# A change to a kernel

A Trainium2 kernel in Tile. Each change is traced through the code before it is run; then its result is given, and at the end why.

## The inputs

From the reference program:

~~~python
D_MODEL = 1024
BATCH = 1
SEQ = 512
DEPTH = 2
CHUNK = 64
N_MIXERS = 2
N_CONV_LAYERS = (DEPTH + 1) // 2
N_SSD_LAYERS = DEPTH // 2
N_MOD = 6
EPS = 1e-6
SC_WIDTH = 3
M_EXPAND = 2
M_D_INNER = M_EXPAND * D_MODEL
M_HEAD_DIM = 64
M_N_HEADS = M_D_INNER // M_HEAD_DIM
M_N_GROUPS = 8
M_HEADS_PER_GROUP = M_N_HEADS // M_N_GROUPS
M_D_STATE = 128
M_CONV_WIDTH = 4
M_CONV_DIM = M_D_INNER + 2 * M_N_GROUPS * M_D_STATE
M_IN_DIM = M_D_INNER + M_CONV_DIM + M_N_HEADS
SSD_CHUNK = CHUNK
D_FF = -(-8 * D_MODEL // (3 * 256)) * 256
kernel_name = "hybrid_shortconv_ssd_streaming_trunk"
_drawn_inputs = setup_inputs
def setup_inputs(seed: int = 0) -> dict:
    key = jax.random.key(seed)
    ks = jax.random.split(key, 20)
    f32 = jnp.float32
    nrm = lambda k, shape, scale: jax.random.normal(k, shape, f32) * scale
    dt_init = jnp.exp(jax.random.uniform(ks[11], (N_SSD_LAYERS, M_N_HEADS), f32,
                                         np.log(1e-3), np.log(1e-1)))
    return {
        "x": nrm(ks[0], (BATCH, SEQ, D_MODEL), 1.0),
        "c": nrm(ks[1], (BATCH, D_MODEL), 1.0),
        "ada_w": nrm(ks[2], (D_MODEL, DEPTH * N_MOD * D_MODEL), 0.5 * D_MODEL ** -0.5),
        "ada_b": nrm(ks[3], (DEPTH * N_MOD * D_MODEL,), 0.02),
        "norm_g": 1.0 + nrm(ks[4], (DEPTH, 4, D_MODEL), 0.02),
        "a_w_in": nrm(ks[5], (N_CONV_LAYERS, D_MODEL, 3 * D_MODEL), D_MODEL ** -0.5),
        "a_conv_w": nrm(ks[6], (N_CONV_LAYERS, SC_WIDTH, D_MODEL), SC_WIDTH ** -0.5),
        "a_w_out": nrm(ks[7], (N_CONV_LAYERS, D_MODEL, D_MODEL), D_MODEL ** -0.5),
        "m_w_in": nrm(ks[8], (N_SSD_LAYERS, D_MODEL, M_IN_DIM), D_MODEL ** -0.5),
        "m_conv_w": nrm(ks[9], (N_SSD_LAYERS, M_CONV_WIDTH, M_CONV_DIM), M_CONV_WIDTH ** -0.5),
        "m_conv_b": nrm(ks[10], (N_SSD_LAYERS, M_CONV_DIM), 0.02),
        "m_dt_bias": dt_init + jnp.log(-jnp.expm1(-dt_init)),
        "m_a_log": jnp.log(jax.random.uniform(ks[12], (N_SSD_LAYERS, M_N_HEADS), f32, 1.0, 16.0)),
        "m_d": 1.0 + nrm(ks[13], (N_SSD_LAYERS, M_N_HEADS), 0.1),
        "m_norm_g": 1.0 + nrm(ks[14], (N_SSD_LAYERS, M_D_INNER), 0.02),
        "m_w_out": nrm(ks[15], (N_SSD_LAYERS, M_D_INNER, D_MODEL), M_D_INNER ** -0.5),
        "f_w_in": nrm(ks[16], (DEPTH, D_MODEL, 2 * D_FF), D_MODEL ** -0.5),
        "f_w_out": nrm(ks[17], (DEPTH, D_FF, D_MODEL), D_FF ** -0.5),
    }
def setup_inputs(seed=0):
    import zlib
    import numpy as np
    out = dict(_drawn_inputs(seed))
    spreads = {}
    factors = {'norm_g': 2.715, 'm_conv_b': 8.0, 'm_d': 28.264, 'm_norm_g': 42.831}
    for name, (base, spread) in spreads.items():
        noise = np.random.default_rng([zlib.crc32(name.encode()), seed]).standard_normal(out[name].shape)
        drawn = base * np.exp(spread * noise) if base else spread * noise
        out[name] = __import__('jax').numpy.asarray(drawn.astype(out[name].dtype))
    for name, factor in factors.items():
        out[name] = (out[name] * factor).astype(out[name].dtype)
    return out
~~~

## The kernel

This version passes the check below. Parts that the changes do not touch are left out, as marked.

~~~python
from contextlib import ExitStack
import concourse.bass as bass
import concourse.tile as tile
from concourse import mybir
from concourse.masks import make_identity, make_upper_triangular
from concourse._compat import with_exitstack
F32 = mybir.dt.float32
F32R = mybir.dt.float32r
AF = mybir.ActivationFunctionType
ALU = mybir.AluOpType
AX = mybir.AxisListType
PSUM = bass.MemoryType.PSUM
DRAM = bass.MemoryType.DRAM
P = 128
T = 512
D = 1024
KD = D // P
DFF = 2816
NF = DFF // P
DIN = 2048
NH = 32
# ... lines 22 to 26 left out
HALVES = (slice(0, 256), slice(256, 512))
FULL = slice(0, 512)
MUL, ADD, SUB = ALU.mult, ALU.add, ALU.subtract
NS = 16
PRODUCTS = (("A", "b11", "a11"), ("B", "b21", "a12"), ("C", "b22", "a12"), ("D", "b12", "s1"),
# ... lines 32 to 39 left out
):
    nc = tc.nc
    dma = nc.sync.dma_start
    dma_s = nc.scalar.dma_start
    act, dve, pe, pool = nc.scalar, nc.vector, nc.tensor, nc.gpsimd
    consts = ctx.enter_context(tc.tile_pool(name="consts", bufs=1))
# ... lines 46 to 48 left out
    wst_p = ctx.enter_context(tc.tile_pool(name="wst", bufs=2))
    whl_p = ctx.enter_context(tc.tile_pool(name="whl", bufs=4))
    hp = ctx.enter_context(tc.tile_pool(name="hp", bufs=1))
    def mm_ps(name):
        return ps.tile([P, T], F32, tag="mm", name=name, bufs=4)
    def aux_ps(name, shape=(P, T)):
        return ps.tile(list(shape), F32, tag="aux", name=name, bufs=4)
    def t2(name):
        return tmp.tile([P, T], F32, tag="t2", name=name, bufs=4)
    ident = consts.tile([P, P], F32, name="ident")
# ... lines 59 to 79 left out
    def turned(rws, cls, n):
        pt = aux_ps("ptr")
        pe.transpose(pt[:, :n], rws[:n, :], ident[:n, :n])
        dve.tensor_copy(cls, pt[:, :n])
    def other_vectors(stage):
# ... lines 85 to 90 left out
        yield
        dve.tensor_copy(d_rows, d16.unsqueeze(2).to_broadcast([16, 2, HD]))
        yield
# ... lines 94 to 97 left out
        yield
    mods = consts.tile([P, 96], F32, name="mods")
    acol = consts.tile([P, 32], F32, name="acol")
    gcol = consts.tile([P, 32], F32, name="gcol")
    xt = [hp.tile([P, D], F32, name=f"x{t}", tag=f"x{t}") for t in range(4)]
    def ada_madd(acc, w, k):
        if k == 0:
            dve.tensor_scalar(acc, w, csil[:, 0:1], None, MUL)
# ... lines 106 to 111 stand in the diff
        q = col0 // P
        pt = bank("ada_ps")
        pe.matmul(pt[:, :32], four, part, start=True, stop=True)
        yield
        for b in range(4):
            r = slice(b * 32, (b + 1) * 32)
            dve.tensor_tensor(mods[r, q:q + KD], pt[r, :32].rearrange("p (q b) -> p q b", b=4)[:, :, b],
                              adab[r, q:q + KD], ADD)
        s, r = divmod(q, 24)
        kind = r // 8
        if kind == 1:
            dve.scalar_tensor_tensor(acol[:, s * 8:s * 8 + KD], mods[:, q:q + KD], 1.0, ncol(s, 0, 0, KD), ADD, MUL)
        elif kind == 2:
            dve.tensor_mul(gcol[:, s * 8:s * 8 + KD], mods[:, q:q + KD], ncol(s, 1, 0, KD))
        yield
# ... lines 127 to 130 left out
    def ada_stage(j0, n, stage):
        res = []
        for b in range(2):
            c0 = b * D + j0 * P
# ... lines 135 to 142 left out
    def ada_first(j, i, staged, cpad):
        acc = ada_p[0].tile([P, 2, P], F32, tag="acc", name="ada0", bufs=2)
# ... lines 145 to 162 left out
        sums = small(2)
# ... lines 164 to 171 left out
    def load_w(srcs, nk=KD, k0=0, later=None):
        st = wst_p.tile([P, 8, 256], F32, tag="wst", name="wst")
        o = 0
        for m, c0, n in srcs:
# ... lines 176 to 189 left out
    def load_wo(m, hf, k0, nk, later=None, stage=None):
        src = m[k0 * P:(k0 + nk) * P, hf * T:(hf + 1) * T].rearrange("(k p) f -> p k f", p=P)
        if stage is None:
            st = wst_p.tile([P, 4, T], F32, tag="wst", name="wsto")
# ... lines 194 to 208 left out
    def load_lead(srcs, tile4, later=None):
        st = wst_p.tile([P, 8, 256], F32, tag="wst", name="wst")
        o = 0
        for m, c0, n in srcs:
# ... lines 213 to 221 left out
                def op(w=w, src=st[:, 4 * i:4 * i + 4, b * P:(b + 1) * P]):
                    split_w(src, w, 4)
# ... lines 224 to 238 left out
    def k_outer(pss, ws, h, sl, order=tuple(range(KD))):
# ... lines 240 to 242 left out
    def in_chunk(w, h):
        pst = mm_ps("ip")
        mm_chunk(pst, w, h)
        return pst
# ... lines 247 to 254 left out
    def put_gates(s, bank=aux_ps):
        pt = bank("ggp")
        pe.transpose(pt[:KD, :P], gcol[:, s * KD:(s + 1) * KD], ident)
        yield
        gr = tmp.tile([KD, P], F32, tag="gr", name="gr", bufs=1)
        dve.tensor_copy(gr, pt[:KD, :P])
        dma(gate_d[s], gr)
        yield
# ... lines 263 to 270 left out
        def value():
            us.append(t2("u")[:, :n])
            dve.tensor_scalar(us[0], src, acol[:, s * 8 + j:s * 8 + j + 1], mods[:, q:q + 1], MUL, ADD)
# ... lines 274 to 294 left out
""".split()
    LATE = 3
    def out_begin(s, w, get_act, K, gg, xn_tile, first, lead, after, stage=None, ys=None, held=None):
# ... lines 298 to 300 left out
        def mm_tiles(hf, ks, tiles, get=get_act):
# ... lines 302 to 367 left out
                dve.scalar_tensor_tensor(xt[t][:, c], self.yg[hf, t], self.st[t]["s1"], xt[t][:, c], MUL, ADD)
# ... lines 369 to 373 left out
                    dve.scalar_tensor_tensor(xt[3][:, c], self.yg[1, 3][:, q], self.st[3]["s1"], xt[3][:, c], MUL, ADD)
# ... lines 375 to 416 left out
            def hi(self, hi, j):
                act.copy(self.h[j][:, 0, HALVES[hi]], self.u[hi, j])
            def lo(self, hi, j):
                sl = HALVES[hi]
                dve.tensor_tensor(self.h[j][:, 1, sl], self.u[hi, j], self.h[j][:, 0, sl].bitcast(F32), SUB)
# ... lines 422 to 430 left out
            def rest(self, i):
                for kk in range(2, KD):
                    mm3(self.acc[i][:, HALVES[1]], self.ws[i], kk, self.h[kk], HALVES[1], False, kk == KD - 1)
# ... lines 434 to 457 left out
    def out_finish(parts, *ready):
        first, second, finish = parts
        for part in (first, second):
# ... lines 461 to 466 left out
    class Units:
        FACTORS = {"P1": ("X", 0, "A"), "P2": ("X", 4, "B"), "P3": ("S", 0, "C"), "P4": ("Z", 4, "A"),
# ... lines 469 to 474 left out
        def cols(self, u, f, kh=None):
            c0 = u % 2 * DFF + (4 + u // 2 * 2 + f) * P
            rows = slice(0, D) if kh is None else slice(kh * T, (kh + 1) * T)
            return self.w1[rows, c0:c0 + P].rearrange("(k p) f -> p k f", p=P)
        def fetch(self, u):
            st, sg = wst_p.tile([P, 16, P], F32, tag="wst", name="wsu"), self.sums_w[:, u % 2]
            self.staged[u] = st, sg
            if u < self.count:
                dma(sg[:, 0], self.cols(u, 1, 0))
                dma(sg[:, 1], self.cols(u, 1, 1))
            if u:
                dma(st[:, 8:12, :], self.cols(u - 1, 1, 0))
            dma(st[:, 0:8, :], self.cols(u, 0))
            if u:
                dma(st[:, 12:16, :], self.cols(u - 1, 1, 1))
            if u < self.count:
                add_(flat2(sg[:, 0]), flat2(sg[:, 1]))
            if u:
                add_(flat2(st[:, 8:12, :]), flat2(self.staged[u - 1][0][:, 0:4, :]))
# ... lines 494 to 497 left out
        def split_x(self, u):
            self.split("X", u, whole(), self.staged[u][0][:, 0:8, :])
        def split_y(self, u):
            self.split("Y", u, whole(), self.staged[u][1].rearrange("p s k f -> p (s k) f"))
        def split_z(self, u):
            self.split("Z", u, whole(), self.staged[u + 1][0][:, 8:16, :])
        def split_s(self, u):
            self.split("S", u, self.s_tile(u), self.staged[u][0][:, 4:8, :])
        def sum_y(self, u):
            st, sg = self.staged[u]
            dve.tensor_add(sg[:, 1], sg[:, 0], st[:, 0:4, :])
        def sum_s(self, u):
            st, sg = self.staged[u]
            dve.tensor_add(st[:, 4:8, :], sg[:, 1], st[:, 4:8, :])
# ... lines 512 to 518 left out
        def product(self, u, q):
            kind, k0, r = self.FACTORS[q]
            if q in self.FIRST:
                self.banks[r, u] = (aux_ps if r == "B" else mm_ps)(f"s{r}")
            dst, w = self.banks[r, u][:, HALVES[0]], self.wts[kind, u]
            for k in range(4):
                for i, (wl, al) in enumerate(((0, 0), (0, 1), (1, 0))):
                    pe.matmul(dst, w[:, wl, k0 + k, :], self.moving(q, k, al), skip_group_check=True,
                              start=q in self.FIRST and k == 0 and i == 0, stop=k == 3 and i == 2)
# ... lines 528 to 531 left out
        def keep(self, u, r, f, part):
            act.copy(self.out_of(u, f)[:, part], self.banks[r, u][:, HALVES[0]])
        def c11(self, u):
            o, lo = self.out_of(u, 0), HALVES[0]
            dve.tensor_add(o[:, lo], self.banks["B", u][:, lo], o[:, lo])
        def c12(self, u):
            o, f, (lo, hi) = self.out_of(u, 0), 4 + u // 2 * 2, HALVES
            dve.tensor_add(o[:, hi], self.banks["C", u][:, lo], o[:, hi])
            if u % 2:
                dve.tensor_mul(o, o, self.gates[f])
            else:
                self.gates[f] = o
                act.activation(o, o, AF.Silu)
        def c22(self, u):
            o, (lo, hi) = self.out_of(u, 1), HALVES
            dve.scalar_tensor_tensor(o[:, hi], self.banks["A", u][:, lo], -1.0, o[:, hi], MUL, SUB)
            if u % 2 == 0:
                act.activation(o[:, hi], o[:, hi], AF.Silu)
        def c21(self, u):
            o, f, lo = self.out_of(u, 1), 5 + u // 2 * 2, HALVES[0]
            act.activation(o[:, lo], self.banks["A", u][:, lo], AF.Copy if u % 2 else AF.Silu, scale=-1.0)
            if u % 2:
                dve.tensor_mul(o, o, self.gates[f])
                self.raw_done(f)
            else:
                self.gates[f] = o
    class Values:
# ... lines 559 to 561 left out
        def value(self, j):
            dst = self.va[:, j, :] if j < 4 else self.vb[j // 2 - 2][:, j % 2, :]
            dve.tensor_add(dst, self.h[j][:, 0, :].bitcast(F32), self.h[j][:, 1, :].bitcast(F32))
        def dst(self, i, ks=slice(0, 4)):
            return [self.tq[i // 2][:, i % 2, hl, ks, :] for hl in range(2)]
        def hi(self, i, src, ks=slice(0, 4), sign=1.0):
            act.activation(self.dst(i, ks)[0], src, AF.Copy, scale=sign)
        def lo(self, i, src, ks=slice(0, 4), sign=1.0):
            hi, lo = self.dst(i, ks)
            if sign == 1.0:
                dve.tensor_tensor(lo, src, hi.bitcast(F32), SUB)
            else:
                dve.scalar_tensor_tensor(lo, src, sign, hi.bitcast(F32), MUL, SUB)
        def first(self):
            va, (lo, hi) = self.va, HALVES
            dve.tensor_tensor(va[:, :, lo], va[:, :, lo], va[:, :, hi], SUB)
        def sums(self, b):
            va, vb, k, (lo, hi) = self.va, self.vb[b], self.half[b], HALVES
            dve.tensor_tensor(va[:, k, hi], vb[:, :, hi], va[:, k, hi], SUB)
            dve.tensor_add(vb[:, :, hi], vb[:, :, hi], va[:, k, lo])
        def four(self, b):
            vb, k, (lo, hi) = self.vb[b], self.half[b], HALVES
            dve.tensor_tensor(vb[:, :, lo], vb[:, :, hi], vb[:, :, lo], SUB)
            self.hi(3, vb[:, :, lo], k)
            self.lo(3, vb[:, :, lo], k)
    def whole():
        return whl_p.tile([P, 2, 8, P], F32R, tag="whl", name="whl")
# ... lines 589 to 595 stand in the diff
    with ExitStack() as ph:
        sums_p, first_p = ExitStack(), ExitStack()
        gx = ph.enter_context(tc.tile_pool(name="gx", bufs=1, side="right", reuse_waits="tile"))
# ... lines 599 to 609 stand in the diff
            return gx.tile([P, D], F32, tag="gg", name="gg", bufs=1)
        def tile4(shape, dtype, name):
            return actp.tile(shape, dtype, tag="a", name=name)
        def xn_tile():
            xn = tile4([P, 2, T], F32, "xn")
            return xn[:, 0, :], xn[:, 1, :]
        h = [hp.tile([P, 2, T], F32R, tag=f"h{j}", name=f"h{j}") for j in range(4)]
        rows = actp.tile([P, 8, P], F32, tag="a", name="rows")
        cpad = rows[:, 4:6, :].rearrange("p a (b c) -> p (a b) c", c=32)
        pool.memset(cpad, 0.0)
        ss = tmp.tile([P, 4], F32, tag="ss4", name="ss", bufs=1)
        xn = [hp.tile([P, D], F32, tag=f"h{4 + t}", name=f"xn{t}") for t in range(4)]
        lead_src = {}
        xf2s = ([ada_p[0].tile([P, 2, T], F32, tag="ada", name="xf") for _ in range(3)]
                + [gx.tile([P, 2, T], F32, tag="gg", name="xf", bufs=1)])
        def lead_load(kp, step=2):
            st = lead_src[kp] = wst_p.tile([P, 2, 768], F32, tag="wst", name="wst_l")
            for k in range(0, 2, step):
                yield
                for i, c0 in enumerate((D, 2 * D, 0)):
                    dma(st[:, k:k + step, i * 256:(i + 1) * 256],
                        w_in0[kp * 256 + k * P:kp * 256 + (k + step) * P, c0:c0 + 256]
                        .rearrange("(k p) f -> p k f", p=P))
            yield
# ... lines 634 to 655 left out
        def rows_root(t, acc, bias=eps_t):
# ... lines 657 to 682 left out
        with tc.manual_schedule(engines={PE_ENGINE, mybir.EngineType.SP, mybir.EngineType.Activation,
# ... lines 684 to 690 left out
            load = lead_load(0, 1)
# ... lines 692 to 800 left out
            def ada_begin(n):
                quarters.extend((c0, kh) for c0 in ada_sets[:n] for kh in range(4))
                del ada_sets[:n]
                for _ in range(3):
                    ada_load()
                return ada_steps()
            def ada_tile():
                return ada_p[0].tile([P, 2, 512], F32, tag="ada", name="ada_st")
            def ada_load():
                if quarters:
                    c0, kh = quarters.pop(0)
# ... lines 812 to 814 left out
            def ada_steps():
                n = 0
                while ada_st:
                    c0, kh, st = ada_st.pop(0)
                    if kh == 0:
                        acc = ada_p[0].tile([P, 512], F32, tag="acc", name="ada_acc", bufs=2)
                        if n % 2 == 0:
                            part = gx.tile([P, 32], F32, tag="fold", name="fold", bufs=2)
# ... lines 823 to 832 left out
            splits, ws, acts, us, ggs = [], [], [], {}, []
            t0 = {}
            def load_pair(p):
                jp, kind = 2 + p // 3 * 2, (1, 2, 0)[p % 3]
                ws.extend(load_w([(w_in0, kind * D + jp * P, 256)], later=splits))
# ... lines 838 to 864 left out
            madds = ada_begin(6)
# ... lines 866 to 872 left out
            lows = [gate_b(0, lead_ps[4])]
            taps(1)
            lows.append(gate_b(1, lead_ps[5]))
            tiles = []
            parts = out_begin(0, w_out0, lambda k: acts[k], KD, ggs, xn_tile, "aux", None,
                              ffn_after(0), ada_tile)
            for k in range(18):
# ... lines 880 to 898 left out
                lows = []
# ... lines 900 to 908 left out
                if k == 9:
                    gates0 = put_gates(0)
# ... lines 911 to 914 left out
            gate_b(KD - 1, tiles[17])()
# ... lines 916 to 924 left out
            lead, todo = ffn_lead(0, tile4), [[] for _ in range(5)]
            ws0 = lead[0](todo[0])
            tail = [load_wo(w_out0, 0, KD - 2, 2, todo[3], ada_tile)]
            ws0 += lead[1](todo[1])
            tail.append(load_wo(w_out0, 1, KD - 4, 4, todo[4], ada_tile))
            ws0 += lead[2](todo[2])
            for op in ops[:2] + todo[0] + todo[3] + todo[1] + todo[4][:1] + todo[2] + todo[4][1:] + ops[2:]:
# ... lines 932 to 943 stand in the diff
        xns = []
        def xn_lead():
            xn = xns.pop(0)
            return xn[:, 0, :], xn[:, 1, :]
        ssd_lead = [lambda later, srcs=srcs: load_lead([(wm_in, c0, n) for c0, n in srcs], tile4l, later)
                    for srcs in (((6144, NH), (DIN, P)), ((DIN + P, P), (2 * DIN, P)),
                                 ((2 * DIN + D, P), (0, P)))]
        h, lead_ps, rest, more = begun
        acts, ws, splits, gates, lows, todo, ggs = {}, list(more), [(), ()], {}, [], [], []
        w2 = f_w_out[0]
        ys, held, bank = [[None] * 4, [None] * 4], {}, {}
        def load_pair(p):
            ws.extend(load_w([(f_w_in[0], p % 2 * DFF + (4 + p // 2 * 2) * P, 256)], later=splits))
        def gate(f, pst):
            gates[f] = t2("g")
            act.activation(gates[f], pst, AF.Silu)
        def a_(name, p, n=1):
            if name == "s1":
                return s1t[:, p:p + n, :]
# ... lines 963 to 984 stand in the diff
            if n == 3:
                yield
                yield from put_gates(1)
        def sums(n):
            for _ in range(n):
                have = len(fins)
                next(madds, None)
                if len(fins) > have:
                    todo.append(ada_end(have))
        wy, w4, ao_p, w_of, a_of = {}, {}, [], {}, {}
        n_s = NS // 2
        def add_(dst, src):
            pool.dma_start(dst, src, accum_op=ADD)
        def w_rows(p, c, n=1):
            return w2[2 * p * P:2 * (p + n) * P, c * T:(c + 1) * T].rearrange("(k p) f -> p k f", p=P)
        def x_load(u):
            dma(wx[u].rearrange("p i r f -> p (i r) f"), w_rows(2 * u, 0, 2))
        def y_load(p):
            wy[p] = hp.tile([P, 2, T], F32, tag=f"h{p}", name="w2y")
            dma(wy[p], w_rows(p, 1))
        def xy_load(p):
            w4[p] = wst_p.tile([P, 4, T], F32, tag="wst", name="w2s")
            for c in range(2):
                dma(w4[p][:, 2 * c:2 * c + 2, :], w_rows(p, c))
# ... lines 1009 to 1027 left out
        def w_prep(item):
# ... lines 1029 to 1034 left out
            if p not in w4 and name[2] == "1":
                todo_w = [(slice(0, 2), wx[p // 2][:, :, int(name[1]) - 1, :])]
            else:
                todo_w = [(q, b_(name, p + q)) for q in range(2)]
# ... lines 1039 to 1050 left out
                dve.tensor_tensor(a_("a11", p, 2), a_("s1", p, 2), a_("a11", p, 2), SUB)
            elif i == 1:
                dve.tensor_add(a_("a12", p, 2), a_("a12", p, 2), a_("a11", p, 2))
        def product(item):
            for sub in range(2):
                for q, (i, p) in enumerate(tiles_s[item[1]]):
                    r = PRODUCTS[i][0]
                    if (r, sub) not in bank:
                        bank[r, sub] = (aux_ps if r in "AB" else mm_ps)(f"c{r}")
                        hf, t = {"B": (0, 0), "A": (0, 2), "C": (1, 0), "D": (1, 2)}[r]
                        ys[hf][t + sub] = bank[r, sub]
                        first = True
                    else:
                        first = False
                    w, a, tk = w_of[item], a_of[item], slice(sub * P, (sub + 1) * P)
                    for k, (wl, al) in enumerate(((0, 0), (1, 0), (0, 1))):
                        pe.matmul(bank[r, sub], a[:, al, q, tk], w[:, wl, q, :], start=first and k == 0,
                                  stop=False, skip_group_check=True)
        def behind(q):
            for t in range(2):
                if q == at["s", per - 1]:
                    held[0, t] = t2("c11")
                    act.copy(held[0, t], bank["A", t])
                elif q == at["s", 4 * per - 1]:
                    held[1, t] = t2("c12")
                    act.copy(held[1, t], bank["D", t])
                elif q == at["s", 5 * per - 1]:
                    dve.tensor_tensor(held[1, t], held[1, t], bank["A", t], SUB)
                elif q == at["s", 6 * per - 1]:
                    held[1, 2 + t] = c22[:, t, :]
                    act.activation(c22[:, t, :], bank["A", t], AF.Copy, scale=-1.0)
            for p in range(n_s):
                if q == 5 + p // 2:
                    add_(b_("b22", p), b_("b12", p))
                if q == 12 + p:
                    add_(b_("b21", p), b_("b22", p))
                if q == 9 + p:
# ... lines 1088 to 1133 stand in the diff
                    ao_p.append(ph.enter_context(tc.tile_pool(name="aop", bufs=3, side="right", reuse_waits="tile")))
                    ao_p[0].tile([P, 2, 2, 256], F32R, tag="ao", name="ao")
                    gotp = ph.enter_context(tc.tile_pool(name="gotp", bufs=1, side="right", reuse_waits="tile"))
                    c22 = gotp.tile([P, 2, T], F32, tag="c22", name="c22")
                if k >= last - 1:
                    w_prep(seq[k - last + 1])
# ... lines 1140 to 1151 stand in the diff
                add_(b_("b12", p), b_("b11", p))
            w_prep(seq[3])
            low_parts()
            leads, lead_ops, tail_w = [], [], [[], []]
            tails = ((0, NF - 2), (1, NF - 4), (1, NF - 2))
            def tail_split(i):
                hf, k0 = tails[i]
                w = whl_p.tile([P, 2, 2, T], F32R, tag="whl", name="whlo")
                split_w(plain[hf, k0], w, 2)
                tail_w[hf] += [(k0 + kk, w, kk) for kk in range(2)]
            for q, item in enumerate(seq):
                if item[0] == "s":
                    product(item)
                else:
# ... lines 1166 to 1173 stand in the diff
                elif q == 24:
                    plain[0, NS + 2] = plain_load(0, NS + 2, flat_half(wx[0], 0))
                if q + 4 < len(seq):
                    w_prep(seq[q + 4])
                if q + 3 < len(seq):
                    a_prep(seq[q + 3])
                if q == 27:
                    st_p.close()
                    lead_p.append(ph.enter_context(tc.tile_pool(name="leadp", bufs=16, reuse_waits="tile")))
                    xns += [tile4l([P, 2, T], F32, "xn") for _ in range(4)]
                    for load in ssd_lead[:2]:
                        leads += load(lead_ops)
                    for xn, (hf, k0) in zip(xns, tails):
                        plain[hf, k0] = plain_load(hf, k0, xn)
# ... lines 1188 to 1190 left out
                elif q == 28:
# ... lines 1192 to 1196 left out
                elif q == 29:
                    tail_split(1)
                elif q == 30:
# ... lines 1200 to 1206 left out
        h, lead_ps, rest, wz1 = begun
    with ExitStack() as ph:
        core = ExitStack()
        yp = ph.enter_context(tc.tile_pool(name="yp", bufs=16, reuse_waits="tile"))
        ysp = ph.enter_context(tc.tile_pool(name="ysp", bufs=5, reuse_waits="tile"))
        sp = core.enter_context(tc.tile_pool(name="sp", bufs=1, reuse_waits="tile"))
# ... lines 1213 to 1220 left out
        def st1(name, bufs=1, shape=(P, T)):
            return sp.tile(list(shape), F32, name=name, tag=name, bufs=bufs)
        def dt_raw(psd):
            raw = t2("raw")[:NH, :]
# ... lines 1225 to 1429 left out
            def sums(self):
                self.ssg = aux_ps("ssg")
                if self.g == NG - 1:
                    pe.matmul(self.ssg, ones, self.accg, start=True, stop=True)
                else:
                    for i in range(2):
                        pe.matmul(self.ssg, ones_r, self.sqs[:, i, :], start=i == 0, stop=i == 1)
# ... lines 1437 to 1628 left out
        with tc.manual_schedule(engines={PE_ENGINE}):
            next(parts[1])
            core.close()
            bp.append(ph.enter_context(tc.tile_pool(name="bp", bufs=13, reuse_waits="tile")))
            gg2.append(make_gg(2, lambda: tile4b([P, D], F32, "gg")))
            begun = out_finish(parts)
    with ExitStack() as ph:
        fo = ph.enter_context(tc.tile_pool(name="fo", bufs=3, reuse_waits="tile"))
        fb = ph.enter_context(tc.tile_pool(name="fb", bufs=1, reuse_waits="tile"))
        h, lead_ps, rest, more = begun
        w1, w2 = f_w_in[1], f_w_out[1]
        NP = NF // 2
        gates = {}
        tq = [fb.tile([P, 2, 2, 4, 256], F32R, tag=f"w2t{i}", name=f"tq{i}") for i in range(2)]
        sums_w = fb.tile([P, 2, 2, 4, P], F32, tag="w2t2", name="sg")
        raw = fb.tile([P, NF, T], F32, tag="raw", name="raw")
        s1t = fb.tile([P, NP, 256], F32, tag="s1t", name="s1t")
# ... lines 1646 to 1655 left out
                t = wst_p.tile([P, 1, 2, D], F32, tag="wst", name="w2s")
# ... lines 1657 to 1665 left out
        def a_(name, p, n=1):
            if name == "s1":
                return s1t[:, p:p + n, :]
            c = int(name[2]) - 1
            v = raw[:, 2 * p:2 * (p + n), :].rearrange("p (i c) t -> p i c t", c=2)
            return v[:, :, c, slice(0, 256) if name[1] == "1" else slice(256, T)]
        def gate(f, pst):
            gates[f] = t2("g")
            act.activation(gates[f], pst, AF.Silu)
        pending = []
        def raw_done(f):
            if f % 4 == 3:
                p, n = f // 2 - 1, 2
            elif f == NF - 1:
                p, n = f // 2, 1
            else:
                return
            pending.append(lambda: dve.tensor_tensor(a_("s1", p, n), a_("a21", p, n), a_("a22", p, n), SUB))
            pending.append(lambda: dve.tensor_tensor(a_("a21", p, n), a_("a11", p, n), a_("a21", p, n), SUB))
# ... lines 1685 to 1688 left out
        def up(f, pst):
            dve.tensor_mul(raw[:, f, :], pst, gates[f])
            raw_done(f)
        UN = 16
        part_of = Units(w1, h, tq, sums_w, lambda u: fo.tile([P, 2, 4, P], F32R, tag="ao", name="wss"),
                        lambda f: raw[:, f, :], gates, raw_done, UN)
        fetch, product, keep = part_of.fetch, part_of.product, part_of.keep
        split_x, split_y, split_z, split_s = part_of.split_x, part_of.split_y, part_of.split_z, part_of.split_s
        sum_y, sum_s, wts = part_of.sum_y, part_of.sum_s, part_of.wts
        c11, c12, c21, c22 = part_of.c11, part_of.c12, part_of.c21, part_of.c22
# ... lines 1699 to 1707 left out
        def w_prep(n):
            w = whl_p.tile([P, 2, 2, T], F32R, tag="whl", name="whlo")
            part = parts[n]
            us = {unit_of[p] for _, p in part}
            if len(us) == 1 and len(part) == 2:
                todo = [(slice(0, 2), b_(us.pop(), PRODUCTS[part[0][0]][1]))]
            else:
                todo = [(slice(q, q + 1), b_(unit_of[p], PRODUCTS[i][1])[:, units[unit_of[p]].index(p):][:, :1])
# ... lines 1716 to 1720 left out
        def a_prep(n):
            a = fo.tile([P, 2, 2, 256], F32R, tag="ao", name="ao")
            part = parts[n]
            if len(part) == 2 and part[0][0] == part[1][0] and part[1][1] == part[0][1] + 1:
                todo = [(slice(0, 2), part[0], 2)]
            else:
                todo = [(slice(q, q + 1), st, 1) for q, st in enumerate(part)]
# ... lines 1728 to 1733 left out
                    dve.tensor_tensor(a_("a11", p, m), a_("s1", p, m), a_("a11", p, m), SUB)
# ... lines 1735 to 1738 left out
        def products(tiles):
            for sub in range(2):
                for n in tiles:
                    for q, (i, p) in enumerate(parts[n]):
                        r = PRODUCTS[i][0]
                        if r not in bank:
                            bank[r] = [(mm_ps if r == "C" else aux_ps)(f"c{r}{t}") for t in range(2)]
                        first = i == {"A": 0, "B": 1, "C": 2, "D": 3}[r] and p == turns[i][0]
                        last = p == turns[i][-1]
                        w, a, tk = w_of[n], a_of[n], slice(sub * P, (sub + 1) * P)
                        for k, (hl, al) in enumerate(((0, 0), (1, 0), (0, 1))):
                            pe.matmul(bank[r][sub], a[:, al, q, tk], w[:, hl, q, :],
                                      start=first and k == 0, stop=last and k == 2, skip_group_check=True)
        with tc.manual_schedule(engines={PE_ENGINE, mybir.EngineType.SP, mybir.EngineType.Activation,
# ... lines 1753 to 1755 left out
            def t3(p):
                i = unit_of[p]
                q = units[i].index(p)
                dve.tensor_tensor(b_(i, "b11", q), b_(i, "b22", q), b_(i, "b11", q), SUB)
            def t2_(i):
                add_(b_(i, "b22"), b_(i, "b12"))
            def t4(i):
                add_(b_(i, "b21"), b_(i, "b22"))
# ... lines 1764 to 1769 stand in the diff
            gate(0, lead_ps[0])
            for j in range(4):
                value(j)
            vs.first()
            vs.hi(0, va[:, :, LO])
            rest(2)
            value(4)
            value(5)
            vs.lo(0, va[:, :, LO])
            rest(1)
            value(6)
            value(7)
            for b, k in enumerate(vs.half):
                vs.sums(b)
                vs.hi(1, vb[b][:, :, HI], k, -1.0)
            gate(1, lead_ps[1])
            vs.hi(2, va[:, :, HI])
            rest(3)
            for b, k in enumerate(vs.half):
                vs.lo(1, vb[b][:, :, HI], k, -1.0)
            vs.lo(2, va[:, :, HI])
            fetch(1)
            rest(4)
            gate(2, lead_ps[4])
            split_x(0)
            sum_y(0)
            rest(5)
            gate(3, lead_ps[5])
            acc = in_chunk(more[0], h)
            up(0, lead_ps[2])
            split_y(0)
            up(1, lead_ps[3])
            acc2 = in_chunk(more[1], h)
            sum_s(0)
# ... lines 1804 to 1809 stand in the diff
                if u + 2 <= UN:
                    fetch(u + 2)
                elif last:
                    tail = []
                    n12 = load_w([(w1, 21 * P, P), (w1, DFF + 20 * P, P)], later=tail)
                product(u, "P1")
                if u:
                    c12(v)
                else:
                    t_four(1)
                    up(3, acc2)
                split_x(u + 1)
                if u:
                    product(v, "P7")
                keep(u, "A", 0, LO)
                product(u, "P5")
                if u:
                    c22(v)
                    s13()
                product(u, "P2")
                keep(u, "C", 1, HI)
# ... lines 1831 to 1836 stand in the diff
                    sum_s(u + 1)
                product(u, "P6")
                if u:
                    c21(v)
                if last:
                    for op in tail[0]:
                        op()
                    n3 = load_w([(w1, DFF + 21 * P, P)], later=tail)
                else:
                    split_y(u + 1)
                product(u, "P3")
                keep(u, "A", 0, HI)
                if not last:
                    split_s(u + 1)
# ... lines 1851 to 1856 left out
            tiles = [in_chunk(wts["X", UN], h)]
            c12(u)
            for op in tail[1]:
                op()
            product(u, "P7")
# ... lines 1862 to 1889 left out
            late = range(5, len(units))
# ... lines 1891 to 1907 left out
            got = {}
# ... lines 1909 to 1921 left out
                    dve.scalar_tensor_tensor(xt[t][:, cx], yg[:, c], st[t]["s1"], xt[t][:, cx], MUL, ADD)
# ... lines 1923 to 1997 left out
_OUTS = [((1, 512, 1024), 'float32')]
# ... lines 1999 to 2016 left out
    got = tuple(r.results[0][f"out_{i}_dram"] for i in range(len(_OUTS)))
    return got[0]
~~~

## The check

Each version is built for the chip and then run in the instruction-level simulator with its race detector on. The run must end, and the outputs must be finite and agree with the reference within bounds. A version can fail by a data race, a semaphore race, a deadlock, NaN or inf, wrong values, a read of memory that it has not written, or a refusal by the build. The simulator fills memory that was never written with NaN and refuses most reads of bytes that still belong to an earlier tile. Tile gives a tile its slot at its first write; tiles of one tag take their slots in the order in which the code first writes them, while other ready work may be reordered; a deadlock over slots is found when the kernel is built.

## Change 1, to the kernel above

~~~diff
--- before.py
+++ after.py
@@ -106,6 +106,11 @@
         else:
             dve.scalar_tensor_tensor(acc, w, csil[:, k:k + 1], acc, MUL, ADD)
     ada_p = []
+    def make_four(four):
+        pool.tensor_tensor(four[:, 0:64], ident[:, 0:64], ident[:, 64:128], ADD)
+        pool.tensor_tensor(four[:, 64:96], four[:, 0:32], four[:, 32:64], ADD)
+        for c0 in (0, 32, 96):
+            pool.tensor_copy(four[:, c0:c0 + 32], four[:, 64:96])
     def ada_fold(acc, dst):
         dve.tensor_reduce(dst, acc.rearrange("p (b r) -> p b r", r=32), axis=AX.X, op=ADD, apply_transpose=True)
     def ada_fin(col0, part, bank=aux_ps):
@@ -589,7 +594,7 @@
     def flat2(ap):
         return ap.rearrange("p k f -> p (k f)")
     ada_sets = []
-    for q0 in (16, 0 + 24, 8 + 24, 16 + 24, 48, 56, 64, 72, 80, 88):
+    for q0 in (16, 0 + 24, 8 + 24, 16 + 24, 48, 56, 64, 72, 80):
         ada_sets += [q0 * P, q0 * P + 512]
     w_in0, w_out0 = a_w_in[0], a_w_out[0]
     wm_in, wm_out = m_w_in[0], m_w_out[0]
@@ -599,11 +604,7 @@
         ada_p.append(sums_p.enter_context(tc.tile_pool(name="adap", bufs=3, side="right", reuse_waits="tile")))
         actp = first_p.enter_context(tc.tile_pool(name="actp", bufs=22, reuse_waits="tile"))
         four = gx.tile([P, P], F32, tag="four", name="four", bufs=1)
-        pool.tensor_tensor(four[:, 0:64], ident[:, 0:64], ident[:, 64:128], ADD)
-        pool.tensor_tensor(four[:, 64:96], four[:, 0:32], four[:, 32:64], ADD)
-        pool.tensor_copy(four[:, 0:32], four[:, 64:96])
-        pool.tensor_copy(four[:, 32:64], four[:, 64:96])
-        pool.tensor_copy(four[:, 96:128], four[:, 64:96])
+        make_four(four)
         def act_tile(name):
             return actp.tile([P, 2, T], F32R, tag="a", name=name)
         def gg_tile():
@@ -932,12 +933,26 @@
                 op()
             begun = out_finish(parts, tail, ws0)
         first_p.close()
-        ffp = ph.enter_context(tc.tile_pool(name="ffp", bufs=NF - NS, reuse_waits="tile"))
+        UN1 = 6
+        ffp = ph.enter_context(tc.tile_pool(name="ffp", bufs=1, reuse_waits="tile"))
         st_p = ExitStack()
         sa = st_p.enter_context(tc.tile_pool(name="sa", bufs=1, reuse_waits="tile"))
-        wx = [sa.tile([P, 2, 2, T], F32, tag=f"wx{u}", name="w2x") for u in range(3)]
+        s_first = [ffp.tile([P, 2, 4, P], F32R, tag="ffx", name="wss")]
+        tq = [ffp.tile([P, 2, 2, 4, 256], F32R, tag="ffa", name="tq0")]
+        s_first.append(ffp.tile([P, 2, 4, P], F32R, tag="ffy", name="wss"))
+        tq.append(sa.tile([P, 2, 2, 4, 256], F32R, tag="wxa", name="tq1"))
+        sums_w = sa.tile([P, 2, 2, 4, P], F32, tag="wxb", name="sg")
         s1t = sa.tile([P, NS // 2, 256], F32, tag="s1t", name="s1t")
         raw = [sa.tile([P, 4, T], F32, tag=f"raw{q}", name=f"raw{q}") for q in (3, 2, 1, 0)][::-1]
+        wx, ff4 = [], []
+        def s_tile(u):
+            return s_first[u] if u < 2 else ffp.tile([P, 2, 4, P], F32R, tag="ff" + "xy"[u % 2], name="wss")
+        def ff_tile(f):
+            if f < NS + 4:
+                if not ff4:
+                    ff4.append(ffp.tile([P, 4, 2, T], F32R, tag="ffa", name="ff4"))
+                return ff4[0][:, f - NS]
+            return ffp.tile([P, 2, T], F32R, tag="ff" + "xy"[f % 2], name=f"ff{f}")
         lead_p = []
         def tile4l(shape, dtype, name):
             return lead_p[0].tile(shape, dtype, tag="b", name=name)
@@ -963,22 +978,25 @@
             q, o = divmod(2 * p, 4)
             v = raw[q][:, o:o + 2 * n, :].rearrange("p (i c) t -> p i c t", c=2)
             return v[:, :, int(name[2]) - 1, HALVES[int(name[1]) - 1]]
+        def raw_done(f):
+            if f % 4 == 3:
+                p = f // 2 - 1
+                lows.append(lambda: dve.tensor_tensor(a_("s1", p, 2), a_("a21", p, 2), a_("a22", p, 2), SUB))
+                lows.append(lambda: dve.tensor_tensor(a_("a21", p, 2), a_("a11", p, 2), a_("a21", p, 2), SUB))
         def up(f, pst):
             g = gates[f]
             if f < NS:
                 dve.tensor_mul(raw[f // 4][:, f % 4, :], pst, g)
-                if f % 4 == 3:
-                    p = f // 2 - 1
-                    lows.append(lambda: dve.tensor_tensor(a_("s1", p, 2), a_("a21", p, 2), a_("a22", p, 2), SUB))
-                    lows.append(lambda: dve.tensor_tensor(a_("a21", p, 2), a_("a11", p, 2), a_("a21", p, 2), SUB))
+                raw_done(f)
                 return
-            a = acts[f] = ffp.tile([P, 2, T], F32R, tag="a", name=f"ff{f}")
+            a = acts[f] = ff_tile(f)
             dve.tensor_mul(g, pst, g)
             act.copy(a[:, 0, :], g)
             lows.append(lambda: dve.tensor_tensor(a[:, 1, :], g, a[:, 0, :].bitcast(F32), SUB))
-        def low_parts():
-            while lows:
+        def low_parts(n=None):
+            while lows and n != 0:
                 lows.pop(0)()
+                n = None if n is None else n - 1
         def ada_end(n):
             yield
             yield from fins[n]
@@ -1088,46 +1106,169 @@
                     dve.tensor_tensor(b_("b11", p), b_("b22", p), b_("b11", p), SUB)
         with tc.manual_schedule(engines={PE_ENGINE, mybir.EngineType.SP, mybir.EngineType.Activation,
                                          mybir.EngineType.DVE, mybir.EngineType.Pool}):
-            load_pair(0)
-            madds = ada_begin(14)
-            for i, f in ((0, 0), (2, 0), (1, 1), (3, 1), (4, 2), (5, 3)):
-                rest(i)
-                if i in (2, 3):
-                    up(f, lead_ps[i])
-                    sums(1)
-                    low_parts()
-                else:
-                    gate(f, lead_ps[i])
-                sums(1)
+            part_of = Units(f_w_in[0], h, tq, sums_w, s_tile, lambda f: raw[f // 4][:, f % 4, :], gates,
+                            raw_done, UN1)
+            va = wst_p.tile([P, 4, T], F32, tag="wst", name="va")
+            vs = Values(h, tq, va, [raw[1][:, 2 * b:2 * b + 2, :] for b in range(2)])
+            lo_, hi_ = HALVES
+            part_of.fetch(0)
+            madds = ada_begin(12)
+            rest(0)
+            gate(0, lead_ps[0])
+            for j in range(4):
+                vs.value(j)
+            vs.first()
+            vs.hi(0, va[:, :, lo_])
+            rest(2)
+            vs.value(4)
+            vs.value(5)
+            vs.lo(0, va[:, :, lo_])
+            rest(1)
+            vs.value(6)
+            vs.value(7)
+            for b in range(2):
+                vs.sums(b)
+            gate(1, lead_ps[1])
+            rest(3)
+            for b, k in enumerate(vs.half):
+                vs.hi(1, vs.vb[b][:, :, hi_], k, -1.0)
+                vs.lo(1, vs.vb[b][:, :, hi_], k, -1.0)
+            rest(4)
+            gate(2, lead_ps[4])
+            vs.hi(2, va[:, :, hi_])
+            vs.lo(2, va[:, :, hi_])
+            part_of.fetch(1)
+            part_of.split_x(0)
+            part_of.sum_y(0)
+            rest(5)
+            gate(3, lead_ps[5])
+            acc = [in_chunk(more[0], h)]
+            up(0, lead_ps[2])
+            part_of.split_y(0)
+            up(1, lead_ps[3])
+            sums(1)
+            acc.append(in_chunk(more[1], h))
+            part_of.sum_s(0)
+            part_of.split_s(0)
+            up(2, acc[0])
+            vs.four(0)
+            sums(2)
             finish = out_begin(1, w2, lambda k: acts[k], NF, ggs, xn_lead, "aux", None,
                                lambda: load_w([(wm_in, P, P)]), ys=ys, held=held)[2]
             plain_tiles = finish(())
-            tiles = []
+            un, fu, pp = part_of, 4 + UN1, UN1 + 2
+            for u in range(UN1):
+                v = u - 1
+                end = u == UN1 - 1
+                if not end:
+                    un.fetch(u + 2)
+                else:
+                    more_n = load_w([(f_w_in[0], (fu + 1) * P, P), (f_w_in[0], DFF + fu * P, P)], later=splits)
+                for step in todo:
+                    next(step, None)
+                un.product(u, "P1")
+                if u:
+                    un.c12(v)
+                else:
+                    vs.four(1)
+                    up(3, acc[1])
+                un.split_x(u + 1)
+                if u:
+                    un.product(v, "P7")
+                un.keep(u, "A", 0, lo_)
+                un.product(u, "P5")
+                if u:
+                    un.c22(v)
+                low_parts(1)
+                un.product(u, "P2")
+                un.keep(u, "C", 1, hi_)
+                if u:
+                    un.product(v, "P4")
+                un.c11(u)
+                sums(1)
+                un.split_z(u)
+                if not end:
+                    un.sum_y(u + 1)
+                    un.sum_s(u + 1)
+                un.product(u, "P6")
+                if u:
+                    un.c21(v)
+                if end:
+                    for op in splits[2]:
+                        op()
+                    more_n += load_w([(f_w_in[0], DFF + (fu + 1) * P, P)], later=splits)
+                else:
+                    un.split_y(u + 1)
+                un.product(u, "P3")
+                un.keep(u, "A", 0, hi_)
+                if not end:
+                    un.split_s(u + 1)
+                sums(1)
+            u = UN1 - 1
+            load_pair(pp)
+            tiles = [in_chunk(un.wts["X", UN1], h)]
+            un.c12(u)
+            for op in splits[3]:
+                op()
+            un.product(u, "P7")
+            gate(fu, tiles[0])
+            sums(2)
+            tiles.append(in_chunk(more_n[0], h))
+            un.c22(u)
+            for op in splits[4]:
+                op()
+            un.product(u, "P4")
+            gate(fu + 1, tiles[1])
+            sums(3)
+            load_pair(pp + 1)
+            tiles.append(in_chunk(more_n[1], h))
+            un.c21(u)
+            for op in splits[5]:
+                op()
+            up(fu, tiles[2])
+            sums(2)
+            tiles.append(in_chunk(more_n[2], h))
+            for op in splits[6]:
+                op()
+            low_parts(1)
+            sums(4)
+            wx01 = sa.tile([P, 2, 2, 2, T], F32, tag="wxa", name="w2x")
+            wx += [wx01[:, 0], wx01[:, 1], sa.tile([P, 2, 2, T], F32, tag="wxb", name="w2x")]
+            low_parts()
+            tiles = {2 + 2 * UN1 + 3: tiles[3]}
             last = 2 * NF - 7
-            for k in range(last + 1):
-                if k % 2 == 0 and k < 2 * NF - 10:
-                    load_pair(k // 2 + 1)
-                if k in (16, 20, 24):
-                    x_load((k - 16) // 4)
+            k0 = 2 + 2 * UN1 + 4
+            ws = {k0 + i: w for i, w in enumerate(ws[2:])}
+            splits = {k0 + i: op for i, op in enumerate(splits[5:])}
+            todo_w, todo_s = [], []
+            def load_pair_at(k):
+                got = []
+                new = load_w([(f_w_in[0], (k - 2) // 2 % 2 * DFF + (4 + (k - 2) // 4 * 2) * P, 256)], later=got)
+                for i in range(2):
+                    ws[k + i], splits[k + i] = new[i], got[i]
+            for k in range(k0, last + 1):
+                if k % 2 == 0 and k + 4 <= last:
+                    load_pair_at(k + 4)
+                if k in (k0, k0 + 4, k0 + 8):
+                    x_load((k - k0) // 4)
                 if k in (last - 2, last - 1):
                     xy_load(n_s - 2 + k - last + 2)
-                tiles.append(in_chunk(ws[k], h))
+                tiles[k] = in_chunk(ws[k], h)
                 for step in todo:
                     next(step, None)
                 q, j = divmod(k - 3, 4)
-                if j < 2 and k > 2:
+                if j < 2:
                     gate(4 + 2 * q + j, tiles[k - 1])
-                elif k:
+                else:
                     up(2 + 2 * q + j, tiles[k - 1])
-                if k + 2 < len(splits):
-                    for op in splits[k + 2]:
-                        op()
+                for op in splits.get(k + 2, ()):
+                    op()
                 low_parts()
-                sums(4 if j < 2 else 3)
+                sums(3 if j == 3 else 4)
                 if k == 2 * NF - 12:
                     ggs.append(make_gg(1, gg_tile))
                 if k == last - 1:
-                    assert next(madds, None) is None and not ada_sets and not quarters
+                    assert next(madds, 0) == 0 and not ada_sets and not quarters
                     sums_p.close()
                     ph.enter_context(tc.tile_pool(name="gap", bufs=1, side="right", reuse_waits="tile")).tile(
                         [P, 216], F32, tag="gap", name="gap")
@@ -1140,12 +1281,11 @@
                     a_prep(seq[k - last + 1])
             w_prep(seq[2])
             a_prep(seq[2])
-            up(NF - 1, tiles[-1])
+            up(NF - 1, tiles[last])
             for step in todo:
                 list(step)
-            rows_g = [put_gates(q, mm_ps) for q in (2, 3)]
-            for step in rows_g:
-                next(step)
+            rows_g = put_gates(2, mm_ps)
+            next(rows_g)
             for p in range(n_s - 2):
                 y_load(p)
             for p in range(n_s):
@@ -1166,8 +1306,8 @@
                     w = w_of[item]
                     plain_tiles(item[1], [(item[2] + kk, w, kk) for kk in range(2)], item[3])
                 behind(q)
-                if q in (0, 5):
-                    list(rows_g[q // 5])
+                if q == 0:
+                    list(rows_g)
                 if q == 13:
                     plain[1, NS] = plain_load(1, NS, flat_half(s1t, 0))
                     plain[0, NS] = plain_load(0, NS, flat_half(s1t, 1))
@@ -1764,6 +1904,31 @@
             va = wst_p.tile([P, 4, T], F32, tag="wst", name="va")
             vb = [fo.tile([P, 2, T], F32, tag="ao", name="vb") for _ in range(2)]
             fetch(0)
+            four = s1t[:, 8, 0:P]
+            make_four(four)
+            def gate_late():
+                st = [raw[:, 18 + 2 * b:20 + 2 * b, :] for b in range(2)]
+                acc = s1t[:, 9:11, :].rearrange("p a b -> p (a b)")
+                part = s1t[:, 8, P:P + 32]
+                quarter = [(n, kh) for n in range(2) for kh in range(4)]
+                def load(i):
+                    if i < len(quarter):
+                        n, kh = quarter[i]
+                        c0 = 88 * P + n * T
+                        dma(st[i % 2], ada_w[kh * 256:(kh + 1) * 256, c0:c0 + T].rearrange("(k p) f -> p k f", p=P))
+                load(0)
+                yield
+                load(1)
+                for i, (n, kh) in enumerate(quarter):
+                    yield
+                    for k in range(2):
+                        ada_madd(acc, st[i % 2][:, k, :], kh * 2 + k)
+                    load(i + 2)
+                    if kh == 3:
+                        ada_fold(acc, part[:, n * 16:n * 16 + 16])
+                yield
+                yield from ada_fin(88 * P, part)
+                yield from put_gates(3)
             vs = Values(h, tq, va, vb)
             value, t_four, (LO, HI) = vs.value, vs.four, HALVES
             rest(0)
@@ -1804,6 +1969,7 @@
             split_s(0)
             up(2, acc)
             t_four(0)
+            late = gate_late()
             for u in range(UN):
                 v = u - 1
                 last = u == UN - 1
@@ -1831,6 +1997,7 @@
                 if u:
                     product(v, "P4")
                 c11(u)
+                next(late, None)
                 split_z(u)
                 if not last:
                     sum_y(u + 1)
~~~

### Trace

1. The diff by hunk.
- `make_four(four)` is factored out. It makes the same Pool ops on `ident`, with the copies in a loop over c0 = 0, 32, 96.
- `ada_sets` drops q0 = 88, leaving 9 kinds, 18 entries.
- `ffp` becomes tags ffx/ffa/ffy with bufs=1. `sa` becomes wxa/wxb/s1t/raw. `wx` starts empty. `s_tile` and `ff_tile` are new.
- `raw_done` is split out of `up`, and `low_parts(n)` takes a count.
- The layer-0 FFN loop starts with six `Units` (f = 4..9), then a tail for f = 10, 11, then chunks k = 18..37 with dicts `ws`, `splits`, `tiles`.
- The assert becomes `next(madds, 0) == 0`. `rows_g` is only `put_gates(2)`.
- Layer 1 gains `gate_late()`, working in `s1t[:, 8:11]` and `raw[:, 18:22]`, stepped once per unit.

2. Space. ffx and ffy: `[P,2,4,P]` and `[P,2,T]` are both 4096 B. ffa: `[P,2,2,4,256]` and `[P,4,2,T]` are both 16384 B. `ffp` totals 24576 B, equal to the old 6 x 4096. wxa: tq1 and wx01 are 16384 B. wxb: 8192 B for both. Together they equal the three old wx tiles of 8192 B. No growth.

3. Slot hand-over on bufs=1 tags. Does `ff4` overwrite live `tq[0]`? Its first write is `up(16)`: 2+2q+j = 16 gives q=6, j=2, k=29, long after the last unit product. `s_tile(u)` for u=2 shares ffx with u=0: `split_s(2)` is emitted after P3 of unit 1, and P3 of unit 0 came earlier. f=20 and f=21 take ffx and ffy after all S weights are used. wx01 is first written at k=18 by `x_load(0)`, after `un.product(u, "P4")`. Each successor follows its predecessor's last reader.

4. `vb` lives in `raw[1]` (f = 4..7). Could unit outputs land on it too soon? `vs.four(0)` precedes the loop and `vs.four(1)` sits in u=0 before any `keep` or `c11`. Both read `vb` first in program order on tracked tiles, so the later writes wait.

5. wst has two slots. `fetch(0)` takes one and `va` the other. `fetch(1)` is emitted after `vs.lo(2, va[:, :, hi_])`, the last read of `va`; `four` reads only `vb` and uses `half[b]` as an index. `fetch(2)` follows `split_s(0)`. At u=5, `more_n` follows `split_s(5)` of u=4, and the second load follows `split_x(6)` and `split_z(5)`.

6. `load_pair(pp)` is a special case: its slot belongs to the first `more_n` stage, yet `splits[3]`, a reader, comes later. Does this lock up? The SP queue stalls on that DMA. `splits[3]` reads data whose DMA was issued earlier, and between them stand `in_chunk`, `c12` and no DMA. Nothing that `splits[3]` needs is behind the stall, so no cycle forms. `load_pair(pp + 1)` follows `splits[4]`, which freed the other slot.

7. Indices of the tail. `splits` holds two empty entries, then `more_n` at 2, 3, 4, pair 8 at 5, 6 and pair 9 at 7, 8. Column f=10 gate comes from `wts["X", 6]`, since `cols(6, 0)` = (4+6)*P. `more_n` is gate 11, up 10, up 11. `k0` = 18; `ws[2:]` maps to 18..21 and `splits[5:]` likewise. Each `splits` list runs before its `in_chunk`: 2 to 6 before k=18, entry 20 at k=18.
 First trip k=18: divmod(15,4) = (3,3), so `up(11, tiles[17])`, which is `tiles[3]`. `load_pair_at(22)` gives (20//2)%2 = 0, f = 4+10 = 14; old pair 10 gives 14. At k=32, chunk 36 gives DFF and f=20. Last trip k=37: `up(20, tiles[36])`, then `up(21, tiles[37])`. Every f from 0 to 21 is covered.

8. The stricter assert. `sums` calls: 1+2 before, 12 in units, 2+3+2+4 after: 26. In the loop up to k=36: 3 at k=18, four groups of 15 for k=19..34, 4+4: 71. Total 97. Twelve sets make 48 quarters; with two madds each, 96 yields, so the 97th call exhausts it. The yields stand in left-out lines; the old count of 130 against 112 fits. The fourth modulation finishes after about 16 steps, in the tail, and its `put_gates(1)` steps once per k, ahead of `make_gg` at k=32.

9. t2 and PSUM. Gates 2 and 3 are consumed by `up(2)` and `up(3)` before unit outputs. At the tail, gates 8 to 11 are at most four, and `c12` and `c21` release 8 and 9. Unit banks A and C use mm, B uses aux; ada aux banks are drained on their next step by DVE adds.

10. `gate_late`. `ada_fin` takes `four` from the enclosing function, rebound to `s1t[:, 8, 0:P]` after `make_four` writes all 128 columns. `part` columns 0..31 are written by two folds. Eight quarters: next 1 loads 0, next 2 loads 1, next 3 does quarter 0, next 10 (u=9) does quarter 7. Next 11 does the matmul, 12 `mods` and `gcol`, 13 the transpose, 14 the DMA to `gate_d[3]`. Sixteen calls suffice.
 Overlap: raw f=18 and 19 are first written by unit 15, f=20 and 21 after the loop; staging ends at u=9. s1t rows 8..10 are next written after `raw_done(19)`, past unit 15, while `part` is read at u=10. q=88 gives divmod(88,24) = (3,16), kind 2, so `gcol[:, 24:32]` before `put_gates(3)`. The reader of `gate_d[3]` lies in left-out lines.

11. Operand legality. `make_four` is Pool on SBUF fp32, lane-local. The Trainium skill says a Pool instruction needs a wait where it reads partitions that another core wrote; each core here reads its own 16, and Tile adds the waits between these ops on `four`. `late` is rebound to a range only after the loop. `wx01[:, 0]` is a view with the old wx shape.

12. Weighing. No certain fault appears. The riskiest new access is the `gate_late` staging in raw and s1t; it closes because unit outputs reach raw f=18 only at u=15. What remains is the unprinted ada yield count behind the new assert and the `gate_d[3]` reader. The forecast is a pass.

Verdict before the run: it passes the check (chance of passing: 82 in 100).

### Result

The version passed the check.

## Why change 1 passed

A near version read memory that it had not written, or went out of bounds:

~~~text
RuntimeError: Attempt to read data for sbuf tensor acol_98 (id: 18) accessed memory that's uninitialized
~~~

From that version to this one:

~~~diff
--- before.py
+++ after.py
@@ -1153,5 +1153,5 @@
             up(2, acc[0])
             vs.four(0)
-            sums(1)
+            sums(2)
             finish = out_begin(1, w2, lambda k: acts[k], NF, ggs, xn_lead, "aux", None,
                                lambda: load_w([(wm_in, P, P)]), ys=ys, held=held)[2]
@@ -1232,5 +1232,5 @@
                 op()
             low_parts(1)
-            sums(3)
+            sums(4)
             wx01 = sa.tile([P, 2, 2, 2, T], F32, tag="wxa", name="w2x")
             wx += [wx01[:, 0], wx01[:, 1], sa.tile([P, 2, 2, T], F32, tag="wxb", name="w2x")]
@@ -1269,5 +1269,5 @@
                     ggs.append(make_gg(1, gg_tile))
                 if k == last - 1:
-                    assert next(madds, None) is None and not ada_sets and not quarters
+                    assert next(madds, 0) == 0 and not ada_sets and not quarters
                     sums_p.close()
                     ph.enter_context(tc.tile_pool(name="gap", bufs=1, side="right", reuse_waits="tile")).tile(
~~~

The place that could most easily break is the step budget of `madds`. Each `sums(n)` advances it n times, and only `sums` appends `ada_end` to `todo` when `fins` grows. For the sets that this `madds` covers, that is the only printed path by which a finished one reaches `acol` or `gcol`; `gate_late` runs `ada_fin` for q0 = 88 itself.

`ada_begin(12)` covers 12 sets, so 48 quarters. At two yields each, as the counts suggest (the body is left out), that is 96. The passing version calls `next` 3 + 12 + 11 + 71 = 97 times by k = 36. `todo` is then stepped at k = 37 and drained by `list(step)`.

The near version has `sums(1)` and `sums(3)` where this one has `sums(2)` and `sums(4)`, so 95 calls. Its last set is q0 = 80, kind 1, which writes `acol[:, 24:32]`. Those columns likely stayed unwritten and were read in the second layer: the message names `acol`, not the columns.

Its check, `next(madds, None) is None`, could not catch this. A bare yield also gives None, and this `next` queues no `ada_end`. The new `next(madds, 0) == 0` holds only when the generator is exhausted, or yields 0. The rule comes from the code. No skill page bears on it.

On a chip. No chip run of this version is shown, and a pass in the simulator leaves that open.

The trace in hindsight. The forecast was right. Step 8 decided it: 97 calls against 96 yields. The 97 recounts correctly; the 96 assumes two yields per quarter. One false number there: "the old count of 130 against 112 fits". The old loop gives 8 before it, 10 for k = 0 to 2, 112 for k = 3 to 34 and 8 for k = 35 and 36, so 138. Step 8 called the assert stricter without saying that the old form also passes an unfinished generator. Step 10 has `four` rebound after `make_four` writes the columns; the diff rebinds it first and then calls `make_four(four)`, which does no harm here.

Step 8's yield count and Step 10's reader of `gate_d[3]` rested on left-out lines. The pass settles in the simulator that the budget suffices and that the late gate row arrives in time.

To carry over. When a change moves work off a generator that is advanced by counted steps, total the steps on the new schedule against its yields. Check also that any exhaustion assert can tell a yielded None from the end.
